# A change to a kernel

A Trainium2 kernel in raw Bass. Each change is traced through the code before it is run; then its result is given, and at the end why.

## The inputs

From the reference program:

~~~python
D_MODEL = 2048
BATCH = 1
SEQ = 128
DEPTH = 1
DEC_BATCH = 1
DEC_SEQ = 512
PAST_LEN = 128
GRID_W = 64
N_HEADS = 12
HEAD_DIM = 128
D_ATTN = N_HEADS * HEAD_DIM
D_SSM = 512
SSM_GROUP = 16
N_GROUPS = D_SSM // SSM_GROUP
STATE_DIM = 64
D_MIX = D_ATTN + D_SSM
D_IN = 3 * D_ATTN + D_SSM
WIN_H = 8
WIN_W = 16
Q_COL_BLOCK = 16
K_COL_BLOCK = 32
N_COL_BLOCKS = GRID_W // Q_COL_BLOCK
CTX_Q_BLOCK = 128
N_EXPERTS = 16
EXPERT_FF = 1024
CAPACITY_FACTOR = 2
EPS = 1e-6
NEG_INF = -1e30
kernel_name = "hymba_natten_s5_ec_diffusion_step"
~~~

The reference program's inputs, by name, type and shape:

~~~text
x_prompt: float32 [1, 128, 2048]
x_sample: float32 [1, 512, 2048]
cache_k: float32 [1, 1, 128, 12, 128]
cache_v: float32 [1, 1, 128, 12, 128]
state_ssm_re: float32 [1, 1, 2, 32, 64]
state_ssm_im: float32 [1, 1, 2, 32, 64]
c: float32 [1, 2048]
c_ctx: float32 [2048]
w_ada: float32 [1, 2048, 12288]
b_ada: float32 [1, 12288]
norm1_g: float32 [1, 2048]
norm2_g: float32 [1, 2048]
w_in: float32 [1, 2048, 5120]
q_norm_g: float32 [1, 128]
k_norm_g: float32 [1, 128]
rel_pos_bias: float32 [1, 12, 15, 31]
ssm_a_re: float32 [1, 2, 32, 64]
ssm_a_im: float32 [1, 2, 32, 64]
ssm_log_dt: float32 [1, 2, 32]
ssm_b_re: float32 [1, 2, 32, 64, 16]
ssm_b_im: float32 [1, 2, 32, 64, 16]
ssm_c_re: float32 [1, 2, 32, 16, 64]
ssm_c_im: float32 [1, 2, 32, 16, 64]
ssm_d: float32 [1, 512]
w_glu: float32 [1, 512, 512]
b_glu: float32 [1, 512]
w_out: float32 [1, 2048, 2048]
w_router: float32 [1, 2048, 16]
w_expert_gate: float32 [1, 16, 2048, 1024]
w_expert_up: float32 [1, 16, 2048, 1024]
w_expert_down: float32 [1, 16, 1024, 2048]
~~~

## The kernel

This version passes the check below. Parts that the changes do not touch are left out, as marked.

~~~python
from contextlib import ExitStack, contextmanager
import math
import numpy as np
import concourse.bass as bass
from concourse import mybir
F32 = mybir.dt.float32
U32 = mybir.dt.uint32
ALU = mybir.AluOpType
ACT = mybir.ActivationFunctionType
AX = mybir.AxisListType.X
P = 128
D = 2048
KT = D // P
N_CTX = 128
N_LAT = 512
TOK = N_CTX + N_LAT
TT = TOK // P
GRID_W = 64
ROWS = N_LAT // GRID_W
HEADS = 12
HD = 128
D_ATTN = HEADS * HD
D_SSM = 512
STATE = 64
SSM_C = 16
MIX_T = (D_ATTN + D_SSM) // P
CHUNKS_M = D_SSM // P
QS = 4
EXPERTS = 16
FF = 1024
CAP_L = 2 * N_LAT // EXPERTS
CAP_C = 2 * N_CTX // EXPERTS
SLOTS = CAP_L + CAP_C
EPS = 1e-6
NEG = -1e30
RPB_W = 31
RPB_H = 15
SPAN = 7 * RPB_W + 32 + 16
RPB_PAD = 16
SEG = 32
NSEG = N_LAT // SEG
BANK = 512
ADA_N = 6 * D // BANK
KEY_START = [0, 64, 192, 256]
VARIANT = [0, 1, 1, 2]
BIAS_OFF = [16, 8, 0]
START = 12
class Chain:
    def __init__(self, eng, sem):
        self.eng, self.sem, self.base, self.k = eng, sem, 0, 0
    def mark(self, ins):
        ins.then_inc(self.sem, 1)
        self.k += 1
    def wait(self):
        self.eng.wait_ge(self.sem, self.base + self.k)
    def link(self, ins):
        self.mark(ins)
        self.wait()
    @contextmanager
    def body(self, i, per):
        start, self.base, self.k = self.base + self.k, self.base + self.k + i * per, 0
        yield
        assert self.k == per, (self.k, per)
        self.base, self.k = start, 0
    def passed(self, n):
        self.base = self.base + n
def trunk_step(nc, t, out):
    ctx = ExitStack()
    with ctx:
        def sb(name, shape, dt=F32):
            return ctx.enter_context(nc.sbuf_tensor(name, shape, dt))
        free = []
        def sem(name):
            return ctx.enter_context(nc.semaphore(name))
        def free_sem(name, start=START):
            s = sem(name)
            free.append((s, start))
            return s
        def apart(eng):
            eng.sem_inc(s_steps, 1)
        mod_d = nc.dram_tensor("mod_rows", (2, 6 * D), F32, kind="Internal").ap()
        h2_d = nc.dram_tensor("h2_rows", (TOK, D), F32, kind="Internal").ap()
        PS = ctx.enter_context(nc.psum_tensor("PS", [P, 8 * BANK], F32))
        def bank(b, n=BANK, at=0):
            return PS[:, b * BANK + at:b * BANK + at + n]
        consts = sb("consts", [P, 352])
        ident, ones = consts[:, 0:128], consts[:, 128:256]
# ... lines 88 to 90 left out
        mixT_ = sb("mixT_", [P, MIX_T * TOK])
# ... lines 92 to 99 left out
        cTv = cT[:, :].rearrange("p (c k) -> p c k", c=2)
# ... lines 101 to 107 left out
        used = [0]
        def at(start):
            used[0] = start
        def take(n, parts=P):
            a = used[0]
            used[0] += n
            assert used[0] <= 31880, used[0]
            return work[0:parts, a:a + n]
# ... lines 116 to 118 left out
        BT = take(2048).rearrange("p (m d c l) -> p m (d c l)", m=4, d=2, c=2)
        CT = take(3072).rearrange("p (m d c l) -> p m d c l", m=4, d=2, c=3)
# ... lines 121 to 130 left out
        cexp = take(2048).rearrange("p (c n) -> p c n", c=2)
        x_in = mixT_[:, 0:D]
        x_n = mixT_[:, D:2 * D]
        bexp = mixT_[:, 4096:4096 + 2048].rearrange("p (c n) -> p c n", c=2)
        bbar = mixT_[:, 6144:6144 + 2048].rearrange("p (c n) -> p c n", c=2)
        bscr = mixT_[:, 8192:8192 + 2048].rearrange("p (c n) -> p c n", c=2)
        at(after_tables)
        w_u = take(2048).rearrange("p (k n) -> p k n", k=KT)
        uT = take(2 * TOK).rearrange("p (d t) -> p d t", d=2)
        BTm = take(512).rearrange("p (d c l) -> p d c l", d=2, c=2)
        CTm = take(768).rearrange("p (d c l) -> p d c l", d=2, c=3)
        E2m = take(512).rearrange("p (c d q s) -> p c d q s", c=2, d=2, q=4)
        E1m = take(256).rearrange("p (c d q s) -> p c d q s", c=2, d=2, q=4)
        lanem = take(24).rearrange("p (n d q) -> p n d q", n=3, d=2)
        finm = take(16).rearrange("p (c d q) -> p c d q", c=2, d=2)
        rot = [take(2 * TOK).rearrange("p (c t) -> p c t", c=2) for _ in range(3)]
        rot_tmp = take(2 * N_LAT).rearrange("p (c t) -> p c t", c=2)
        prod = [take(4 * TOK).rearrange("p (c t) -> p c t", c=4) for _ in range(2)]
        rin = take(2 * TOK).rearrange("p (c t) -> p c t", c=2)
        gsc = take(2 * TOK).rearrange("p (c t) -> p c t", c=2)
        back = mixT_[:, 4 * TOK:8 * TOK].rearrange("p (c t) -> p c t", c=4)
        y_u = mixT_[:, 8 * TOK:9 * TOK]
        w_glu = take(2048).rearrange("p (k n) -> p k n", k=4)
        sig_u = [take(TOK) for _ in range(2)]
        fin_rows = [take(128, 32) for _ in range(2)]
        at(0)
        w_qkv = [take(6144).rearrange("p (k c n) -> p k c n", k=KT, c=3) for _ in range(2)]
        spans = take(HEADS * SPAN).rearrange("p (h s) -> p h s", h=HEADS)
        span = take(SPAN)
        biasm = [take(768).rearrange("p (v n) -> p v n", v=3) for _ in range(2)]
        qT = [take(TOK) for _ in range(2)]
        kT = [take(TOK) for _ in range(2)]
        vS = [take(TOK).rearrange("p (t n) -> p t n", t=TT) for _ in range(2)]
        sq = [take(TOK) for _ in range(2)]
        rstd = take(TOK)
        kc_in = [take(128) for _ in range(2)]
        kcT = [take(128) for _ in range(2)]
# ... lines 168 to 171 left out
        probsT_half = take(2 * P)
        at(0)
        w_out_ring = [take(8192).rearrange("p (k n) -> p k n", k=MIX_T) for _ in range(2)]
        x1 = hT_[:, :].rearrange("p (t d) -> p t d", t=TT)
        scale2 = take(2 * D).rearrange("p (c n) -> p c n", c=2)
        shift2 = take(2 * D).rearrange("p (c n) -> p c n", c=2)
        norm2 = take(D)
        w_r = take(256).rearrange("p (k e) -> p k e", k=KT)
        aff = take(TT * 16).rearrange("p (t e) -> p t e", t=TT)
        stat = take(40).rearrange("p (t n) -> p t n", t=TT)
# ... lines 182 to 196 left out
        RING = 3
# ... lines 198 to 223 left out
        s_ada_mm = free_sem("s_ada_mm")
        s_mod = free_sem("s_mod")
        s_modout = [free_sem(f"s_modout{i}", 16) for i in range(2)]
        s_modrow = sem("s_modrow")
        s_modT = sem("s_modT")
        s_mods = sem("s_mods")
        s_hlat = sem("s_hlat")
        s_hctx = sem("s_hctx")
        s_rows = sem("s_rows")
        s_ract = sem("s_ract")
        s_rdve = sem("s_rdve")
        s_lane = sem("s_lane")
        s_tab = sem("s_tab")
        s_bbar = sem("s_bbar")
        s_bct = sem("s_bct")
        s_bcev = sem("s_bcev")
        s_wu = sem("s_wu")
        s_u = free_sem("s_u")
        s_uev = free_sem("s_uev")
        s_urev = sem("s_urev")
        s_smcopy = sem("s_smcopy")
        s_bu = sem("s_bu")
        s_rmul = free_sem("s_rmul")
        s_rot = sem("s_rot")
        s_radd = sem("s_radd")
        s_scan = free_sem("s_scan")
        s_back = free_sem("s_back")
        s_backp = free_sem("s_backp")
        s_y = free_sem("s_y")
        s_yu = free_sem("s_yu")
        s_g = free_sem("s_g")
        s_finT = sem("s_finT")
        s_finout = sem("s_finout")
        s_wglu = sem("s_wglu")
        s_glu = sem("s_glu")
        s_sig = sem("s_sig")
# ... lines 260 to 292 left out
        s_n2rows = sem("s_n2rows")
        s_ss2 = free_sem("s_ss2")
        s_h2 = sem("s_h2")
        s_x1out = sem("s_x1out")
        s_h2out = [sem(f"s_h2out{i}") for i in range(2)]
        s_h2T = sem("s_h2T")
        s_h2Tev = sem("s_h2Tev")
        s_logit = sem("s_logit")
        s_nmx = sem("s_nmx")
        s_eaff = sem("s_eaff")
        s_aff = sem("s_aff")
        s_affT = sem("s_affT")
        s_affev = sem("s_affev")
        s_top = sem("s_top")
        s_topT = sem("s_topT")
        s_slot = sem("s_slot")
        s_gate2 = sem("s_gate2")
        s_w = [sem(f"s_w{i}") for i in range(RING)]
        s_row = sem("s_row")
        s_gath = [sem(f"s_gath{i}") for i in range(2)]
        s_xsT = sem("s_xsT")
        s_xsev = sem("s_xsev")
        s_gu = free_sem("s_gu")
        s_sg = sem("s_sg")
        s_hh = free_sem("s_hh")
        s_hhT = free_sem("s_hhT")
        s_hhev = sem("s_hhev")
        s_dn = free_sem("s_dn")
        s_ye = free_sem("s_ye")
        s_scat = sem("s_scat")
        s_added = free_sem("s_added")
        s_cload = sem("s_cload")
        s_xss = sem("s_xss")
        s_finm = free_sem("s_finm")
        s_fin = sem("s_fin")
        s_epool = sem("s_epool")
        s_dve = sem("s_dve")
        s_pool = sem("s_pool")
        s_x1sq = sem("s_x1sq")
        s_biased = sem("s_biased")
        s_rsum = sem("s_rsum")
        s_rstd = sem("s_rstd")
        s_h2m = sem("s_h2m")
        y_out, new_k, new_v, st_re, st_im = (out[n] for n in ("y", "new_k", "new_v", "st_re", "st_im"))
        w_in_v = t["w_in"].rearrange("(k p) n -> p k n", p=P)
        w_ada_v = t["w_ada"].rearrange("(k p) n -> p k n", p=P)
        w_out_v = t["w_out"].rearrange("(k p) n -> p k n", p=P)
        w_gate_v = t["w_gate"].rearrange("e (k p) n -> p e k n", p=P)
        w_up_v = t["w_up"].rearrange("e (k p) n -> p e k n", p=P)
        w_down_v = t["w_down"].rearrange("e (k p) n -> p e k n", p=P)
        def windows(a):
            if a == 4:
                return [(64, TT - 1, 0, P)]
            first = KEY_START[a]
            if first % P == 0:
                local = [(64, first // P, 0, P), (64 + P, first // P + 1, 0, P)]
            else:
                return [(0, first // P, 64, P), (P, first // P + 1, 0, P), (64 + 256, None, 0, P),
                        (2 * P, first // P + 2, 0, 64)]
            return local + [(64 + 256, None, 0, P)]
        def min_heads(n):
            return min(n, HEADS) if isinstance(n, int) else n
        def heads_in_turn(eng, step):
            step(0, 0, 0, None)
            with eng.Fori(0, HEADS // 2 - 1) as i:
                step(2 * i + 1, 1, i, 2 * i)
                step(2 * i + 2, 0, i + 1, 2 * i + 1)
            step(HEADS - 1, 1, HEADS // 2 - 1, HEADS - 2)
            step(None, 0, None, HEADS - 1)
        block = ctx.enter_context(nc.Block())
        @block.sync
        def _(sp):
            for s, n in free:
                sp.sem_inc(s, n)
            sp.dma_start(consts[:, :], t["consts"]).then_inc(s_const, 16)
            with sp.Fori(0, TT) as i:
                sp.wait_ge(s_xn, START + i)
                apart(sp)
                sp.dma_start(x_in, t["x"][bass.ds(i * P, P), :]).then_inc(s_x, 16)
            with sp.Fori(0, ADA_N // 2) as i:
                for s in range(2):
                    n = 2 * i + s
                    sp.wait_ge(s_ada_mm, START + n - 1)
                    apart(sp)
                    sp.wait_ge(s_mod, START + n - 1)
                    apart(sp)
                    sp.dma_start(w_ada_ring[s], w_ada_v[:, :, bass.ds(n * BANK, BANK)]).then_inc(s_ada[s], 16)
                    sp.dma_start(b_ada_ring[s], t["b_ada"][:, bass.ds(n * BANK, BANK)].to_broadcast([2, BANK]))\
                        .then_inc(s_ada[s], 16)
            for s in range(2):
                sp.wait_ge(s_modout[s], 16 + 16 * (ADA_N // 2))
            for c in range(2):
                sp.dma_start(modrow[c * 32:(c + 1) * 32, :], mod_d[c, 0:2 * D].rearrange("(r n) -> r n", n=P))\
                    .then_inc(s_modrow, 16)
            sp.wait_ge(s_bct, 8)
            sp.wait_ge(s_modT, 1)
            sp.dma_start(w_glu, t["w_glu"].rearrange("(k p) n -> p k n", p=P)).then_inc(s_wglu, 16)
            with sp.Fori(0, CHUNKS_M) as m:
                sp.wait_ge(s_u, START + m)
                apart(sp)
                sp.dma_start(w_u, w_in_v[:, :, bass.ds(m * P + 3 * D_ATTN, P)]).then_inc(s_wu, 16)
            sp.wait_ge(s_mixu, 4)
            sp.wait_ge(s_finout, 32)
            for qc in range(16):
                src = bass.AP(t["rpb"].tensor, qc, [[RPB_W, 8], [RPB_W * RPB_H, HEADS], [1, SPAN]])
                sp.dma_start(spans[qc * 8:(qc + 1) * 8, :, :], src).then_inc(s_span, 16)
            with sp.Fori(0, HEADS // 2) as i:
                for s in range(2):
                    h = 2 * i + s
                    sp.wait_ge(s_vmm, START + 2 * h - 2)
                    apart(sp)
                    for j in range(3):
                        sp.dma_start(w_qkv[s][:, :, j, :], w_in_v[:, :, bass.ds(h * P + j * D_ATTN, P)])\
                            .then_inc(s_wqkv[s], 16)
                    sp.wait_ge(s_kcT, START + h - 1)
                    apart(sp)
                    sp.wait_ge(s_pv, START + 5 * h - 5)
                    apart(sp)
                    sp.dma_start(kc_in[s], t["cache_k"][:, bass.ds(h * P, P)]).then_inc(s_cache[s], 16)
                    sp.dma_start(vc[s], t["cache_v"][:, bass.ds(h * P, P)]).then_inc(s_cache[s], 16)
            sp.wait_ge(s_pv, START + 5 * HEADS)
            sp.wait_ge(s_o, START + 5 * HEADS)
            for s in range(2):
                sp.wait_ge(s_kvout[s], 32 + 32 * (HEADS // 2))
            sp.dma_start(x1, t["x"].rearrange("(t p) d -> p t d", p=P)).then_inc(s_xre, 16)
            with sp.Fori(0, 2) as i:
                for s in range(2):
                    n = 2 * i + s
                    sp.wait_ge(s_omm, START + 5 * n - 5)
                    apart(sp)
                    sp.dma_start(w_out_ring[s], w_out_v[:, :, bass.ds(n * BANK, BANK)]).then_inc(s_wout[s], 16)
                    sp.wait_ge(s_x1, START + 5 * n - 5)
                    apart(sp)
                    for c in range(2):
                        sp.dma_start(gate1[s][:, c, :],
# ... lines 428 to 438 left out
            with sp.Fori(0, EXPERTS) as e:
                for j in range(6):
# ... lines 441 to 449 left out
                    else:
                        src = w_down_v[:, bass.ds(e, 1), :, (j - 4) * 1024:(j - 3) * 1024]
                        dst = w_ring[j % RING].rearrange("p (k n) -> p k n", k=8)
                    sp.dma_start(dst, src.rearrange("p e k n -> p (e k) n")).then_inc(s_w[j % RING], 16)
            sp.wait_ge(s_scat, 16 * EXPERTS)
        @block.scalar
        def _(act):
# ... lines 457 to 460 left out
            for dst, name in ((r_are, "a_re"), (r_aim, "a_im"), (r_h0r, "h0_re"), (r_h0i, "h0_im")):
                act.dma_start(dst, t[name]).then_inc(s_rows, 16)
            act.wait_ge(s_bzero, 2)
            for c, name in enumerate(("b_re", "b_im")):
# ... lines 465 to 484 left out
            act.activation(r_tmp[7], r_tmp[5], ACT.Sin).then_inc(s_ract, 1)
            with act.Fori(0, TT) as i:
                act.wait_ge(s_x, 16 * (i + 1))
                act.wait_ge(s_xt, START + 4 * i)
                act.activation(x_n, x_in, ACT.Square, accum_out=small[:, 0:1]).then_inc(s_xsum, 1)
                act.wait_ge(s_xsum, i + 1)
                act.wait_ge(s_eps, 1)
                act.activation(small[:, 1:2], small[:, 0:1], ACT.Sqrt, bias=eps[:, :], scale=1 / D).then_inc(s_xss, 1)
                for b in range(4):
                    act.wait_ge(s_xt, START + 4 * i + b + 1)
                    act.activation(hT[:, 4 * b:4 * b + 4, bass.ds(i * P, P)], bank(4 + b).rearrange("p (k t) -> p k t", k=4),
                                   ACT.Copy).then_inc(s_xev, 1)
            with act.Fori(0, ADA_N // 2) as i:
                for s in range(2):
                    act.wait_ge(s_mod, START + 2 * i + s + 1)
                    act.dma_start(mod_d[:, bass.ds((2 * i + s) * BANK, BANK)], mod_ring[s]).then_inc(s_modout[s], 16)
            for n in range(4):
                act.wait_ge(s_bct, n + 1)
                c, d = n // 2, n % 2
                dst = BT.rearrange("p m (d c l) -> p d c m l", d=2, c=2)[:, d, c]
                act.activation(dst, bank(4 + n).rearrange("p (m l) -> p m l", m=4), ACT.Copy).then_inc(s_bcev, 1)
            for n in range(4):
                act.wait_ge(s_bct, 4 + n + 1)
                c, d = n // 2, n % 2
                src = bank(n).rearrange("p (m l) -> p m l", m=4)
                if c == 0:
                    act.activation(CT[:, :, d, 0, :], src, ACT.Copy)
                act.activation(CT[:, :, d, c + 1, :], src, ACT.Copy, scale=-1.0).then_inc(s_bcev, 1)
            act.wait_ge(s_bcev, 8)
            act.wait_ge(s_mods, 1)
            act.wait_ge(s_xev, START + 4 * TT)
            for k in range(KT):
                act.activation(hT[:, k, N_LAT:TOK], hT[:, k, N_LAT:TOK], ACT.Identity, bias=shift1[:, k:k + 1],
                               scale=scale1[:, k:k + 1]).then_inc(s_hctx, 1)
            act.wait_ge(s_tab, 1)
            with act.Fori(0, CHUNKS_M) as m:
                act.wait_ge(s_y, START + 8 * m)
                act.wait_ge(s_back, START + 8 * m)
                act.wait_ge(s_backp, START + 8 * m)
                act.wait_ge(s_finm, START + 8 * m)
                one = [(BTm.rearrange("p d c l -> p (d c l)"), BT[:, bass.ds(m, 1), :].rearrange("p m l -> p (m l)")),
                       (CTm.rearrange("p d c l -> p (d c l)"),
                        CT.rearrange("p m d c l -> p m (d c l)")[:, bass.ds(m, 1), :].rearrange("p m l -> p (m l)"))]
                for dst, src in ((E2m, E2), (E1m, E1)):
                    src = src.rearrange("p c (d m q) s -> p (c d) m (q s)", d=2, m=4)[:, :, bass.ds(m, 1), :]
                    one.append((dst.rearrange("p c d q s -> p (c d) (q s)"), src.rearrange("p a m n -> p a (m n)")))
                for n, which in enumerate((0, 5, 6)):
                    src = lanev[:, which, :].rearrange("p (d m q) -> p d m q", d=2, m=4)[:, :, bass.ds(m, 1), :]
                    one.append((lanem[:, n], src.rearrange("p d m q -> p d (m q)")))
                for dst, src in one:
                    act.activation(dst, src, ACT.Copy).then_inc(s_smcopy, 1)
                act.wait_ge(s_u, START + m + 1)
                act.wait_ge(s_yu, START + m)
                act.activation(uT[:, 0, 0:N_LAT].rearrange("p (r c) -> p r c", r=ROWS),
                               bank(6).rearrange("p (c r) -> p r c", r=ROWS), ACT.Copy).then_inc(s_uev, 1)
                act.activation(uT[:, 0, N_LAT:TOK], bank(7, N_CTX), ACT.Copy).then_inc(s_uev, 1)
                act.wait_ge(s_yu, START + m + 1)
                act.activation(gT[:, bass.ds(m, 1), :].rearrange("p m t -> p (m t)"), y_u, ACT.Gelu_apprx_tanh)\
                    .then_inc(s_g, 1)
            act.wait_ge(s_finT, 1)
            for c in range(2):
                act.activation(fin_rows[c], bank(6, P, P * c)[0:32, :], ACT.Copy).then_inc(s_sig, 1)
            act.wait_ge(s_sig, 2)
            act.dma_start(st_re, fin_rows[0]).then_inc(s_finout, 16)
            act.dma_start(st_im, fin_rows[1]).then_inc(s_finout, 16)
            for mo in range(4):
                act.wait_ge(s_glu, mo + 1)
                if mo >= 2:
                    act.wait_ge(s_mixu, mo - 1)
                act.activation(sig_u[mo % 2], bank(2 * (mo % 2), TOK), ACT.Sigmoid, bias=b_glu_c[:, mo:mo + 1])\
                    .then_inc(s_sig, 1)
            def slot(g, gs, k):
# ... lines 557 to 565 left out
                if 1 <= k < 6:
# ... lines 567 to 570 left out
                    if w == 4 * P:
                        act.activation(probsT_half[64:P, 0:P], bank(7, P)[64:P, :], ACT.Copy)
                        act.activation(probsT_half[0:64, P:2 * P], bank(7, P, 3 * P)[0:64, :], ACT.Copy)
                        act.activation(probsT[:, 0:2 * P], bank(7, 2 * P, P), ACT.Copy).then_inc(s_pTev, 1)
                    else:
                        act.activation(probsT[:, 0:w], bank(7, w), ACT.Copy).then_inc(s_pTev, 1)
            def root(h, which):
                act.wait_ge(s_ss, START + 2 * h + which + 1)
                act.activation(rstd, bank(4, TOK), ACT.Sqrt, bias=eps[:, :], scale=1 / HD).then_inc(s_root, 1)
            def step(h, s, pair, g):
# ... lines 581 to 589 left out
                act.wait_ge(s_kcT, START + h + 1)
                act.activation(kcT[s], bank(5, P), ACT.Copy).then_inc(s_kcev, 1)
                act.wait_ge(s_kmm, h + 1)
                act.activation(sq[1], bank(2 - 2 * s, TOK), ACT.Square).then_inc(s_sq, 1)
# ... lines 594 to 600 left out
                act.wait_ge(s_knT, h + 1)
                act.activation(knat[s], bank(5, P), ACT.Copy).then_inc(s_knev, 1)
                act.wait_ge(s_knev, START + h + 1)
                act.dma_start(new_k[:, bass.ds(h * P, P)], knat[s]).then_inc(s_kvout[s], 16)
                slot(g, gs, 3)
                slot(g, gs, 4)
                act.wait_ge(s_vmm, START + 2 * h + 1)
                act.wait_ge(s_pv, START + 5 * h - 5)
                act.activation(vS[s][:, 0:4, :].rearrange("p t n -> p (t n)"), bank(2 * s), ACT.Copy).then_inc(s_vev, 1)
                slot(g, gs, 5)
                act.wait_ge(s_vmm, START + 2 * h + 2)
                act.activation(vS[s][:, 4, :], bank(2 * s + 1, P), ACT.Copy).then_inc(s_vev, 1)
                act.wait_ge(s_vev, START + 2 * h + 2)
                act.dma_start(new_v[:, bass.ds(h * P, P)], vS[s][:, 4, :]).then_inc(s_kvout[s], 16)
                slot(g, gs, 6)
            act.wait_ge(s_padz, 1)
            heads_in_turn(act, step)
            with act.Fori(0, 2) as i:
                for s in range(2):
                    n = 2 * i + s
                    for tt in range(TT):
                        act.wait_ge(s_x1, START + 5 * n + tt + 1)
                        act.wait_ge(s_ss2, START + 5 * n + tt)
                        act.activation(junk, x1[:, tt, bass.ds(n * BANK, BANK)], ACT.Square,
                                       accum_out=ssq[:, tt, bass.ds(n, 1)]).then_inc(s_ss2, 1)
            for tt in range(TT):
                act.wait_ge(s_ssum, tt + 1)
# ... lines 628 to 643 left out
            act.wait_ge(s_logit, TT)
            act.dma_start(gate2[0:CAP_L, :], mod_d[1:2, 5 * D:6 * D].to_broadcast([CAP_L, D])).then_inc(s_gate2, 16)
            act.dma_start(gate2[CAP_L:SLOTS, :], mod_d[0:1, 5 * D:6 * D].to_broadcast([CAP_C, D])).then_inc(s_gate2, 16)
            def tokens_out(e, s):
                for b in range(4):
                    act.wait_ge(s_xsT, 4 * e + b + 1)
                    act.activation(xsT[s][:, 4 * b:4 * b + 4, :].rearrange("p k s -> p (k s)"),
                                   bank(5 - b % 2, 4 * SLOTS), ACT.Copy).then_inc(s_xsev, 1)
            def hidden_out(e, f):
                act.wait_ge(s_hhT, START + 2 * e + f + 1)
                act.activation(actT[:, 4 * f:4 * f + 4, :].rearrange("p k s -> p (k s)"), bank(4 + f, 4 * SLOTS), ACT.Copy)\
                    .then_inc(s_hhev, 1)
            def expert(e, s, last=False):
                for f in range(2):
                    act.wait_ge(s_gu, START + 4 * e + 2 * f + 1)
                    act.wait_ge(s_hh, START + 2 * e)
                    act.activation(act_g[:, f * BANK:(f + 1) * BANK], bank(2 * f)[0:SLOTS, :], ACT.Silu).then_inc(s_sg, 1)
                act.wait_ge(s_dn, START + 4 * e)
                hidden_out(e, 0)
                if not last:
                    tokens_out(e + 1, 1 - s)
                hidden_out(e, 1)
            act.wait_ge(s_x1out, 16 * TT)
            tokens_out(0, 0)
            with act.Fori(0, EXPERTS // 2 - 1) as i:
                expert(2 * i, 0)
                expert(2 * i + 1, 1)
            expert(EXPERTS - 2, 0)
            expert(EXPERTS - 1, 1, last=True)
        @block.tensor
        def _(pe):
            def turn(dst, src, parts=P):
                return pe.transpose(dst, src, ident[0:parts, 0:parts])
            pe.wait_ge(s_const, 16)
            pe.wait_ge(s_small, 96)
# ... lines 679 to 681 left out
            pe.wait_ge(s_rdve, 3)
            for n, src in enumerate((r_tmp[2], r_tmp[7], r_tmp[6], r_tmp[10], r_tmp[11], r_h0r, r_h0i)):
                last = turn(bank(1, 32, 32 * n), src, 32)
            last.then_inc(s_lane, 1)
            with pe.Fori(0, TT) as i:
                pe.wait_ge(s_xn, START + i + 1)
                for b in range(4):
                    pe.wait_ge(s_xev, START + 4 * i)
                    for k in range(4):
                        last = turn(bank(4 + b, P, k * P), x_n[:, (4 * b + k) * P:(4 * b + k + 1) * P])
                    last.then_inc(s_xt, 1)
            pe.wait_ge(s_ct, 1)
            with pe.Fori(0, ADA_N // 2) as i:
                for s in range(2):
                    pe.wait_ge(s_ada[s], 32 * (i + 1))
                    pe.wait_ge(s_mod, START + 2 * i + s - 1)
                    for k in range(KT):
                        last = pe.matmul(bank(2 + s)[0:2, :], cTv[:, :, k], w_ada_ring[s][:, k, :],
                                         start=(k == 0), stop=(k == KT - 1))
                    last.then_inc(s_ada_mm, 1)
            pe.wait_ge(s_bbar, 1)
            pe.wait_ge(s_xev, START + 4 * TT)
            for n in range(4):
                c, d = n // 2, n % 2
                for m in range(4):
                    last = turn(bank(4 + n, P, m * P), bbar[:, c, (d * 4 + m) * P:(d * 4 + m + 1) * P])
                last.then_inc(s_bct, 1)
            pe.wait_ge(s_cload, 256)
            pe.wait_ge(s_mod, START + ADA_N)
            pe.wait_ge(s_pcol, 2)
            for n in range(4):
                c, d = n // 2, n % 2
                for m in range(4):
                    last = turn(bank(n, P, m * P), cexp[:, c, (d * 4 + m) * P:(d * 4 + m + 1) * P])
                last.then_inc(s_bct, 1)
            pe.wait_ge(s_modrow, 32)
            pe.wait_ge(s_bcev, 4)
            turn(bank(4, 64), modrow, 64).then_inc(s_modT, 1)
            def bu(m, j):
                q, d = j // 2, j % 2
                pe.wait_ge(s_rmul, START + 8 * m + j)
                rows = slice(32 * q, 32 * q + 32)
                for c in range(2):
                    for col, n in ((0, N_LAT), (N_LAT, N_CTX)):
                        last = pe.matmul(bank(2 * c, n, col), BTm[rows, d, c, :], uT[rows, d, col:col + n],
                                         start=True, stop=True)
                last.then_inc(s_bu, 1)
            def y(m, j):
                q, d = j // 2, j % 2
                pe.wait_ge(s_back, START + 8 * m + j + 1)
                pe.wait_ge(s_backp, START + 8 * m + j + 1)
                if j == 0:
                    pe.wait_ge(s_yu, START + m)
                for col, n in ((0, N_LAT), (N_LAT, N_CTX)):
                    for x, kind in enumerate((0, 1, 2, 2)):
                        last = pe.matmul(bank(4, n, col)[32 * q:32 * q + 32, :], CTm[:, d, kind, 32 * q:32 * q + 32],
                                         back[:, x, col:col + n], start=(d == 0 and x == 0), stop=(d == 1 and x == 3))
                last.then_inc(s_y, 1)
            with pe.Fori(0, CHUNKS_M) as m:
                pe.wait_ge(s_wu, 16 * (m + 1))
                pe.wait_ge(s_uev, START + 2 * m)
                pe.wait_ge(s_bcev, 8)
                for col, n, ready in ((0, N_LAT, s_hlat), (N_LAT, N_CTX, s_hctx)):
                    for k in range(KT):
                        pe.wait_ge(ready, k + 1)
                        last = pe.matmul(bank(6, n, col), w_u[:, k, :], hT[:, k, col:col + n], start=(k == 0),
                                         stop=(k == KT - 1))
                last.then_inc(s_u, 1)
                pe.wait_ge(s_smcopy, 7 * (m + 1))
                pe.wait_ge(s_uev, START + 2 * (m + 1))
                pe.wait_ge(s_urev, m + 1)
                bu(m, 0)
                for j in range(8):
                    if j < 7:
                        bu(m, j + 1)
                    y(m, j)
            pe.wait_ge(s_fin, CHUNKS_M)
            for c in range(2):
                last = turn(bank(6, P, P * c)[0:32, :], fin[:, 32 * c:32 * c + 32])
            last.then_inc(s_finT, 1)
            pe.wait_ge(s_wglu, 16)
            pe.wait_ge(s_g, START + CHUNKS_M)
            for mo in range(4):
                if mo >= 2:
                    pe.wait_ge(s_sig, 2 + mo - 1)
                for col, n in ((0, N_LAT), (N_LAT, N_CTX)):
                    for mk in range(4):
                        last = pe.matmul(bank(2 * (mo % 2), n, col), w_glu[:, mk, mo * P:(mo + 1) * P],
                                         gT[:, mk, col:col + n], start=(mk == 0), stop=(mk == 3))
                last.then_inc(s_glu, 1)
            def slot(g, gs, k):
                if g is None:
                    return
                if k < 5:
# ... lines 776 to 782 left out
                    if k < 4:
                        pe.matmul(bank(6, 256), q, kT[gs][:, KEY_START[k]:KEY_START[k] + 256], start=True, stop=True)
                        pe.matmul(bank(6, P, 256), q, kcT[gs], start=True, stop=True).then_inc(s_sc, 1)
                    else:
                        pe.matmul(bank(6, P), q, kT[gs][:, N_LAT:TOK], start=True, stop=True).then_inc(s_sc, 1)
                if 1 <= k < 6:
                    n = 5 * g + k - 1
# ... lines 790 to 814 left out
            def values(h, s, tile):
                if tile == 0:
                    pe.wait_ge(s_qn, h + 1)
                for k in range(KT):
                    last = pe.matmul(bank(2 * s, P, tile * P), hT[:, k, tile * P:(tile + 1) * P], w_qkv[s][:, k, 2, :],
                                     start=(k == 0), stop=(k == KT - 1))
                if tile >= 3:
                    last.then_inc(s_vmm, 1)
# ... lines 823 to 906 left out
            turn(bank(0, 16, 16)[0:SLOTS, :], top_f, 16).then_inc(s_topT, 1)
            def turn_tokens(e, s, landed, first=False):
                pe.wait_ge(s_gath[s], landed)
                for b in range(4):
                    if b == 1 and not first:
                        pe.wait_ge(s_hhev, 2 * e - 1)
                    if b >= 2:
                        pe.wait_ge(s_xsev, 4 * e + b - 1)
                    for k in range(4):
                        last = turn(bank(5 - b % 2, SLOTS, k * SLOTS), xs[s][:, (4 * b + k) * P:(4 * b + k + 1) * P], SLOTS)
                    last.then_inc(s_xsT, 1)
            def turn_hidden(e, f):
                pe.wait_ge(s_hh, START + 2 * e + f + 1)
                for k in range(4):
                    last = turn(bank(4 + f, SLOTS, k * SLOTS), act_h[:, (4 * f + k) * P:(4 * f + k + 1) * P], SLOTS)
                last.then_inc(s_hhT, 1)
            def expert(e, s, pair, last_one=False):
                pe.wait_ge(s_xsev, 4 * e + 4)
                for j in range(4):
# ... lines 926 to 954 left out
        def _(dve):
            ch = Chain(dve, s_dve)
            TT_, TS_, STT = dve.tensor_tensor, dve.tensor_scalar, dve.scalar_tensor_tensor
# ... lines 958 to 974 left out
            MAGIC = 1.5 * 2.0 ** 23
# ... lines 976 to 998 left out
            ch.link(TT_(r[8], r[8], r_aim, ALU.mult))
            ch.mark(TT_(r[10], r[10], r[13], ALU.add))
            ch.link(TT_(r[11], r[11], r[8], ALU.subtract))
            ch.mark(TT_(r[10], r[10], r[12], ALU.mult))
            TT_(r[11], r[11], r[12], ALU.mult).then_inc(s_rdve, 1)
            dve.wait_ge(s_lane, 1)
            dve.tensor_copy(lane[:, :], bank(1, 224)).then_inc(s_pcol, 1)
            with dve.Fori(0, TT) as i, ch.body(i, 1):
                dve.wait_ge(s_xss, i + 1)
                ch.link(dve.reciprocal(small[:, 9:10], small[:, 1:2]))
                TS_(x_n, x_in, small[:, 9:10], None, ALU.mult).then_inc(s_xn, 1)
            ch.passed(TT)
            with dve.Fori(0, ADA_N // 2) as i:
                for s in range(2):
                    dve.wait_ge(s_ada_mm, START + 2 * i + s + 1)
                    dve.wait_ge(s_modout[s], 16 + 16 * i)
                    TT_(mod_ring[s], bank(2 + s)[0:2, :], b_ada_ring[s], ALU.add).then_inc(s_mod, 1)
            dve.wait_ge(s_modT, 1)
            for c in range(2):
                ch.mark(STT(scale1[:, c * 16:c * 16 + 16], bank(4, 16, c * 32 + 16), 1.0, norm1_c, ALU.add, ALU.mult))
                last = dve.tensor_copy(shift1[:, c * 16:c * 16 + 16], bank(4, 16, c * 32))
                if c == 0:
                    ch.mark(last)
            last.then_inc(s_mods, 1)
            ch.wait()
            dve.wait_ge(s_mods, 1)
            dve.wait_ge(s_xev, START + 4 * TT)
            for k in range(KT):
                TS_(hT[:, k, 0:N_LAT], hT[:, k, 0:N_LAT], scale1[:, 16 + k:17 + k], shift1[:, 16 + k:17 + k], ALU.mult,
                    ALU.add).then_inc(s_hlat, 1)
            def rotate_in(m, j):
                dve.wait_ge(s_rot, 8 * m + j + 1)
                dve.wait_ge(s_bu, 8 * m + j + 1)
                R = rot[j % 3]
                for x, (src, ph) in enumerate(((0, 0), (2, 1), (2, 0), (0, 1))):
                    last = TT_(prod[j % 2][:, x], bank(src, TOK), R[:, ph], ALU.mult)
                last.then_inc(s_rmul, 1)
# ... lines 1036 to 1065 left out
            with dve.Fori(0, CHUNKS_M) as m, ch.body(m, 18):
# ... lines 1067 to 1081 left out
                dve.wait_ge(s_g, START + m)
                STT(y_u, uT[:, 0, :], ssm_d_c[:, bass.ds(m, 1)], bank(4, TOK), ALU.mult, ALU.add).then_inc(s_yu, 1)
            ch.passed(18 * CHUNKS_M)
            ch.link(dve.tensor_copy(small[:, 8:9], fin[:, 0:1]))
            dve.sem_inc(s_fin, CHUNKS_M)
            for mo in range(4):
                dve.wait_ge(s_sig, 2 + mo + 1)
                dve.wait_ge(s_g, START + CHUNKS_M)
                ch.mark(TT_(mixT[:, HEADS + mo, 0:N_LAT].rearrange("p (c r) -> p r c", r=ROWS),
                            gT[:, mo, 0:N_LAT].rearrange("p (r c) -> p r c", r=ROWS),
# ... lines 1092 to 1098 left out
            def slot(g, gs, k):
                if g is None:
                    return
                if k < 5:
# ... lines 1103 to 1105 left out
                    if k < 4:
                        dve.wait_ge(s_biasm, START + g + 1)
                        TT_(bank(6, 256), bank(6, 256), biasm[gs][:, VARIANT[k], :], ALU.add).then_inc(s_biased, 1)
                        dve.wait_ge(s_biased, 4 * g + k + 1)
                    dve.tensor_reduce(small[:, 2 + b:3 + b], bank(6, w), AX, ALU.max, negate=True).then_inc(s_mx, 1)
                if k >= 2:
                    a, n = k - 2, 5 * g + k - 2
# ... lines 1113 to 1115 left out
                if k < 5:
# ... lines 1117 to 1119 left out
                    TS_(probs[b][:, 64:64 + w], probs[b][:, 64:64 + w], small[:, 6 + b:7 + b], None, ALU.mult)\
                        .then_inc(s_pn, 1)
            def normed(h, s, which, dst, src, gain, done):
                dve.wait_ge(s_root, START + 2 * h + which + 1)
                dve.reciprocal(rstd, rstd).then_inc(s_rstd, 1)
                dve.wait_ge(s_rstd, 2 * h + which + 1)
                STT(dst, bank(src, TOK), gain, rstd, ALU.mult, ALU.mult).then_inc(done, 1)
            def step(h, s, pair, g):
                gs = 1 - s
                if h is None:
                    for k in range(7):
                        slot(g, gs, k)
                    return
                slot(g, gs, 0)
                normed(h, s, 0, qT[s], 2 * s, q_gain[:, :], s_qn)
                slot(g, gs, 1)
                normed(h, s, 1, kT[s], 2 - 2 * s, k_gain, s_kn)
                for k in range(2, 7):
                    slot(g, gs, k)
# ... lines 1139 to 1155 left out
            def norm(tt):
                c = 0 if tt < 4 else 1
                dve.wait_ge(s_nroot, tt + 1)
                ch.link(dve.reciprocal(stat[:, tt, 1:2], stat[:, tt, 5:6]))
                if tt >= 2:
                    dve.wait_ge(s_h2out[tt % 2], 16 * (tt // 2))
                    dve.wait_ge(s_h2T, 4 * (tt - 1))
                STT(h2[tt % 2], x1[:, tt, :], stat[:, tt, 1:2], scale2[:, c, :], ALU.mult, ALU.mult).then_inc(s_h2m, 1)
            def route(tt):
                dve.wait_ge(s_logit, tt + 1)
                dve.tensor_reduce(stat[:, tt, 2:3], bank(4 + tt % 2, 16), AX, ALU.max, negate=True).then_inc(s_nmx, 1)
                dve.wait_ge(s_eaff, tt + 1)
                ch.link(dve.reciprocal(stat[:, tt, 4:5], stat[:, tt, 3:4]))
                TS_(aff[:, tt, :], aff[:, tt, :], stat[:, tt, 4:5], None, ALU.mult).then_inc(s_aff, 1)
# ... lines 1170 to 1196 left out
            def expert(e, s):
                for f in range(2):
# ... lines 1199 to 1201 left out
                    cols = slice(f * BANK, (f + 1) * BANK)
                    TT_(act_h[:, cols], bank(2 * f + 1)[0:SLOTS, :], act_g[:, cols], ALU.mult).then_inc(s_hh, 1)
                dve.wait_ge(s_added, START + e)
                for j in range(4):
# ... lines 1206 to 1213 left out
        def _(pool):
            ch = Chain(pool, s_pool)
            TT_ = pool.tensor_tensor
            pool.memset(mixT_[:, 4096:4096 + 2048], 0.0).then_inc(s_bzero, 1)
            pool.memset(cexp.rearrange("p c n -> p (c n)"), 0.0).then_inc(s_bzero, 1)
            def complex_product(re, im, a, b, scratch):
                t0, t1 = scratch
                ch.mark(TT_(t0, a[0], b[0], ALU.mult))
                ch.link(TT_(t1, a[1], b[1], ALU.mult))
                ch.link(TT_(re, t0, t1, ALU.subtract))
                ch.mark(TT_(t0, a[0], b[1], ALU.mult))
                ch.link(TT_(t1, a[1], b[0], ALU.mult))
                ch.link(TT_(im, t0, t1, ALU.add))
            pool.wait_ge(s_bload, 64)
            pool.wait_ge(s_pcol, 2)
            def spread(x):
                return x.rearrange("p (t n) -> p t n", t=32)
# ... lines 1231 to 1255 left out
            def table(m, j):
# ... lines 1257 to 1262 left out
                R = rot[j % 3]
                e1 = [E1m[:, c, d, q, :].unsqueeze(2).to_broadcast([P, NSEG, SEG]) for c in range(2)]
                e2 = [E2m[:, c, d, q, :].unsqueeze(1).to_broadcast([P, NSEG, SEG]) for c in range(2)]
                def grid(x):
                    return x[:, 0:N_LAT].rearrange("p (a s) -> p a s", a=NSEG)
# ... lines 1268 to 1275 left out
            def add_parts(m, j):
                n = 8 * m + j
                pool.wait_ge(s_rmul, START + n + 1)
                apart(pool)
                pool.wait_ge(s_scan, START + n)
                apart(pool)
                pr = prod[j % 2]
                ch.mark(TT_(rin[:, 0], pr[:, 0], pr[:, 1], ALU.add))
                TT_(rin[:, 1], pr[:, 2], pr[:, 3], ALU.subtract).then_inc(s_radd, 1)
# ... lines 1285 to 1336 left out
            def gather(e, s):
                if not isinstance(e, int) or e > 1:
                    pool.wait_ge(s_scat, 16 * e - 16)
                    apart(pool)
                    pool.wait_ge(s_xsT, 4 * e - 4)
                    apart(pool)
                pool.tensor_copy(row_now[s], slot_row[:, bass.ds(e, 1)] if not isinstance(e, int) else
                                 slot_row[:, e:e + 1]).then_inc(s_row, 1)
                pool.wait_ge(s_row, e + 1)
                apart(pool)
                pool.indirect_dma_start(xs[s], None, h2_d, bass.IndirectOffsetOnAxis(ap=row_now[s], axis=0))\
                    .then_inc(s_gath[s], 16)
            def scatter(e, s):
                if not isinstance(e, int) or e > 0:
                    pool.wait_ge(s_scat, 16 * e)
                    apart(pool)
                pool.sem_inc(s_added, 1)
                pool.wait_ge(s_ye, START + 4 * e + 4)
                apart(pool)
                pool.indirect_dma_start(y_out, bass.IndirectOffsetOnAxis(ap=row_now[s], axis=0), y_e[s], None,
                                        compute_op=ALU.add).then_inc(s_scat, 16)
# ... lines 1358 to 1372 left out
def kernel(**inputs):
# ... lines 1374 to 1403 left out
    t = {n: nc.dram_tensor(f"in_{n}", v.shape, _mybir.dt.from_np(v.dtype), kind="ExternalInput").ap()
         for n, v in arrays.items()}
    shapes = {"y": (TOK, D), "new_k": (P, D_ATTN), "new_v": (P, D_ATTN), "st_re": (32, P), "st_im": (32, P)}
    out = {n: nc.dram_tensor(f"out_{n}", s, F32, kind="ExternalOutput").ap() for n, s in shapes.items()}
# ... lines 1408 to 1415 left out
~~~

## The check

Each version is built for the chip and then run in the instruction-level simulator with its race detector on. The run must end, and the outputs must be finite and agree with the reference within bounds. A version can fail by a data race, a semaphore race, a deadlock, NaN or inf, wrong values, a read of memory that it has not written, or a refusal by the build. The simulator fills memory that was never written with NaN and refuses most reads of bytes that still belong to an earlier tile.

## Change 1, to the kernel above

~~~diff
--- before.py
+++ after.py
@@ -40,7 +40,8 @@
 SEG = 32
 NSEG = N_LAT // SEG
 BANK = 512
-ADA_N = 6 * D // BANK
+ADA_MIX = 2 * D // BANK
+ADA_LATE = 4 * D // (8 * CHUNKS_M)
 KEY_START = [0, 64, 192, 256]
 VARIANT = [0, 1, 1, 2]
 BIAS_OFF = [16, 8, 0]
@@ -150,9 +151,15 @@
         gsc = take(2 * TOK).rearrange("p (c t) -> p c t", c=2)
         back = mixT_[:, 4 * TOK:8 * TOK].rearrange("p (c t) -> p c t", c=4)
         y_u = mixT_[:, 8 * TOK:9 * TOK]
+        fin_rows = [take(128, 32) for _ in range(2)]
+        b_late = [take(ADA_LATE, 1) for _ in range(2)]
+        row_late = [take(ADA_LATE, 2) for _ in range(2)]
+        before_late = used[0]
+        w_late = [x.rearrange("p (k n) -> p k n", k=KT)
+                  for x in (mixT_[:, 9 * TOK:9 * TOK + KT * ADA_LATE], take(KT * ADA_LATE))]
+        at(before_late)
         w_glu = take(2048).rearrange("p (k n) -> p k n", k=4)
         sig_u = [take(TOK) for _ in range(2)]
-        fin_rows = [take(128, 32) for _ in range(2)]
         at(0)
         w_qkv = [take(6144).rearrange("p (k c n) -> p k c n", k=KT, c=3) for _ in range(2)]
         spans = take(HEADS * SPAN).rearrange("p (h s) -> p h s", h=HEADS)
@@ -238,6 +245,10 @@
         s_bct = sem("s_bct")
         s_bcev = sem("s_bcev")
         s_wu = sem("s_wu")
+        s_late = [sem(f"s_late{i}") for i in range(2)]
+        s_late_mm = free_sem("s_late_mm")
+        s_late_row = free_sem("s_late_row")
+        s_late_out = [free_sem(f"s_late_out{i}", 16) for i in range(2)]
         s_u = free_sem("s_u")
         s_uev = free_sem("s_uev")
         s_urev = sem("s_urev")
@@ -302,7 +313,6 @@
         s_eaff = sem("s_eaff")
         s_aff = sem("s_aff")
         s_affT = sem("s_affT")
-        s_affev = sem("s_affev")
         s_top = sem("s_top")
         s_topT = sem("s_topT")
         s_slot = sem("s_slot")
@@ -325,10 +335,8 @@
         s_xss = sem("s_xss")
         s_finm = free_sem("s_finm")
         s_fin = sem("s_fin")
-        s_epool = sem("s_epool")
         s_dve = sem("s_dve")
         s_pool = sem("s_pool")
-        s_x1sq = sem("s_x1sq")
         s_biased = sem("s_biased")
         s_rsum = sem("s_rsum")
         s_rstd = sem("s_rstd")
@@ -369,7 +377,7 @@
                 sp.wait_ge(s_xn, START + i)
                 apart(sp)
                 sp.dma_start(x_in, t["x"][bass.ds(i * P, P), :]).then_inc(s_x, 16)
-            with sp.Fori(0, ADA_N // 2) as i:
+            with sp.Fori(0, ADA_MIX // 2) as i:
                 for s in range(2):
                     n = 2 * i + s
                     sp.wait_ge(s_ada_mm, START + n - 1)
@@ -380,19 +388,29 @@
                     sp.dma_start(b_ada_ring[s], t["b_ada"][:, bass.ds(n * BANK, BANK)].to_broadcast([2, BANK]))\
                         .then_inc(s_ada[s], 16)
             for s in range(2):
-                sp.wait_ge(s_modout[s], 16 + 16 * (ADA_N // 2))
+                sp.wait_ge(s_modout[s], 16 + 16 * (ADA_MIX // 2))
             for c in range(2):
                 sp.dma_start(modrow[c * 32:(c + 1) * 32, :], mod_d[c, 0:2 * D].rearrange("(r n) -> r n", n=P))\
                     .then_inc(s_modrow, 16)
             sp.wait_ge(s_bct, 8)
             sp.wait_ge(s_modT, 1)
-            sp.dma_start(w_glu, t["w_glu"].rearrange("(k p) n -> p k n", p=P)).then_inc(s_wglu, 16)
+            sp.wait_ge(s_tab, 1)
             with sp.Fori(0, CHUNKS_M) as m:
                 sp.wait_ge(s_u, START + m)
                 apart(sp)
                 sp.dma_start(w_u, w_in_v[:, :, bass.ds(m * P + 3 * D_ATTN, P)]).then_inc(s_wu, 16)
+                for j in range(8):
+                    sp.wait_ge(s_late_mm, START + 8 * m + j - 1)
+                    apart(sp)
+                    cols = bass.ds(m * (8 * ADA_LATE) + (2 * D + j * ADA_LATE), ADA_LATE)
+                    sp.dma_start(w_late[j % 2], w_ada_v[:, :, cols]).then_inc(s_late[j % 2], 16)
+                    sp.dma_start(b_late[j % 2], t["b_ada"][:, cols]).then_inc(s_late[j % 2], 16)
+            sp.wait_ge(s_late_mm, START + 8 * CHUNKS_M)
+            sp.dma_start(w_glu, t["w_glu"].rearrange("(k p) n -> p k n", p=P)).then_inc(s_wglu, 16)
             sp.wait_ge(s_mixu, 4)
             sp.wait_ge(s_finout, 32)
+            for s in range(2):
+                sp.wait_ge(s_late_out[s], 16 + 16 * (4 * CHUNKS_M))
             for qc in range(16):
                 src = bass.AP(t["rpb"].tensor, qc, [[RPB_W, 8], [RPB_W * RPB_H, HEADS], [1, SPAN]])
                 sp.dma_start(spans[qc * 8:(qc + 1) * 8, :, :], src).then_inc(s_span, 16)
@@ -494,7 +512,7 @@
                     act.wait_ge(s_xt, START + 4 * i + b + 1)
                     act.activation(hT[:, 4 * b:4 * b + 4, bass.ds(i * P, P)], bank(4 + b).rearrange("p (k t) -> p k t", k=4),
                                    ACT.Copy).then_inc(s_xev, 1)
-            with act.Fori(0, ADA_N // 2) as i:
+            with act.Fori(0, ADA_MIX // 2) as i:
                 for s in range(2):
                     act.wait_ge(s_mod, START + 2 * i + s + 1)
                     act.dma_start(mod_d[:, bass.ds((2 * i + s) * BANK, BANK)], mod_ring[s]).then_inc(s_modout[s], 16)
@@ -538,6 +556,13 @@
                 act.activation(uT[:, 0, 0:N_LAT].rearrange("p (r c) -> p r c", r=ROWS),
                                bank(6).rearrange("p (c r) -> p r c", r=ROWS), ACT.Copy).then_inc(s_uev, 1)
                 act.activation(uT[:, 0, N_LAT:TOK], bank(7, N_CTX), ACT.Copy).then_inc(s_uev, 1)
+                for j in range(8):
+                    act.wait_ge(s_late_mm, START + 8 * m + j + 1)
+                    act.wait_ge(s_late_out[j % 2], 16 + 16 * (4 * m + j // 2))
+                    act.activation(row_late[j % 2], bank(6 + j % 2, ADA_LATE)[0:2, :], ACT.Copy).then_inc(s_late_row, 1)
+                    act.wait_ge(s_late_row, START + 8 * m + j + 1)
+                    act.dma_start(mod_d[:, bass.ds(m * (8 * ADA_LATE) + (2 * D + j * ADA_LATE), ADA_LATE)], row_late[j % 2])\
+                        .then_inc(s_late_out[j % 2], 16)
                 act.wait_ge(s_yu, START + m + 1)
                 act.activation(gT[:, bass.ds(m, 1), :].rearrange("p m t -> p (m t)"), y_u, ACT.Gelu_apprx_tanh)\
                     .then_inc(s_g, 1)
@@ -691,7 +716,7 @@
                         last = turn(bank(4 + b, P, k * P), x_n[:, (4 * b + k) * P:(4 * b + k + 1) * P])
                     last.then_inc(s_xt, 1)
             pe.wait_ge(s_ct, 1)
-            with pe.Fori(0, ADA_N // 2) as i:
+            with pe.Fori(0, ADA_MIX // 2) as i:
                 for s in range(2):
                     pe.wait_ge(s_ada[s], 32 * (i + 1))
                     pe.wait_ge(s_mod, START + 2 * i + s - 1)
@@ -707,7 +732,7 @@
                     last = turn(bank(4 + n, P, m * P), bbar[:, c, (d * 4 + m) * P:(d * 4 + m + 1) * P])
                 last.then_inc(s_bct, 1)
             pe.wait_ge(s_cload, 256)
-            pe.wait_ge(s_mod, START + ADA_N)
+            pe.wait_ge(s_mod, START + ADA_MIX)
             pe.wait_ge(s_pcol, 2)
             for n in range(4):
                 c, d = n // 2, n % 2
@@ -737,9 +762,17 @@
                         last = pe.matmul(bank(4, n, col)[32 * q:32 * q + 32, :], CTm[:, d, kind, 32 * q:32 * q + 32],
                                          back[:, x, col:col + n], start=(d == 0 and x == 0), stop=(d == 1 and x == 3))
                 last.then_inc(s_y, 1)
+            def late_rows(m, j):
+                pe.wait_ge(s_late[j % 2], 32 * (4 * m + j // 2 + 1))
+                pe.wait_ge(s_late_row, START + 8 * m + j - 1)
+                dst = bank(6 + j % 2, ADA_LATE)[0:2, :]
+                for k in range(KT):
+                    pe.matmul(dst, cTv[:, :, k], w_late[j % 2][:, k, :], start=(k == 0), stop=False)
+                pe.matmul(dst, ones[0:1, 0:2], b_late[j % 2], start=False, stop=True).then_inc(s_late_mm, 1)
             with pe.Fori(0, CHUNKS_M) as m:
                 pe.wait_ge(s_wu, 16 * (m + 1))
                 pe.wait_ge(s_uev, START + 2 * m)
+                pe.wait_ge(s_late_row, START + 8 * m)
                 pe.wait_ge(s_bcev, 8)
                 for col, n, ready in ((0, N_LAT, s_hlat), (N_LAT, N_CTX, s_hctx)):
                     for k in range(KT):
@@ -754,8 +787,10 @@
                 for j in range(8):
                     if j < 7:
                         bu(m, j + 1)
+                    late_rows(m, j)
                     y(m, j)
             pe.wait_ge(s_fin, CHUNKS_M)
+            pe.wait_ge(s_late_row, START + 8 * CHUNKS_M)
             for c in range(2):
                 last = turn(bank(6, P, P * c)[0:32, :], fin[:, 32 * c:32 * c + 32])
             last.then_inc(s_finT, 1)
@@ -1008,7 +1043,7 @@
                 ch.link(dve.reciprocal(small[:, 9:10], small[:, 1:2]))
                 TS_(x_n, x_in, small[:, 9:10], None, ALU.mult).then_inc(s_xn, 1)
             ch.passed(TT)
-            with dve.Fori(0, ADA_N // 2) as i:
+            with dve.Fori(0, ADA_MIX // 2) as i:
                 for s in range(2):
                     dve.wait_ge(s_ada_mm, START + 2 * i + s + 1)
                     dve.wait_ge(s_modout[s], 16 + 16 * i)
~~~

### Trace

1. The diff, hunk by hunk.
- Constants: `ADA_N` (24) goes; `ADA_MIX` = 4096/512 = 8 and `ADA_LATE` = 8192/32 = 256 arrive.
- Layout: `fin_rows` moves ahead of `w_glu`; `b_late`, `row_late`, `w_late` are new; `w_glu` and `sig_u` overlay `w_late[1]`.
- Semaphores: `s_late[2]`, `s_late_mm`, `s_late_row`, `s_late_out[2]` are added; `s_affev`, `s_epool`, `s_x1sq` are dropped.
- Sync: the ada loop makes 4 trips; an `s_tab` wait is added; each chunk makes 8 late loads; `w_glu` loads after the chunks; there are final `s_late_out` waits.
- Scalar: the ada loop is shortened; 8 row copies and 8 DMAs to `mod_d` are added per chunk.
- Tensor: the ada loop is shortened; `late_rows` is added on banks 6 and 7, with extra waits before the u matmuls and the fin transposes.
- Vector: the ada loop is shortened.

2. Coverage of the modulation rows. The early loop covers n = 0..7, columns 0..4095. `modrow` reads `mod_d[c, 0:2 * D]`, which is the same range. The wait `16 + 16 * (ADA_MIX // 2)` = 80 equals the start of 16 plus four DMAs per slot. Late columns are `m * 2048 + 4096 + 256 * j`: m=0,j=0 gives 4096..4351; m=1,j=3 gives 6912..7167; m=3,j=7 gives 12032..12287. All 6·D columns are written exactly once. `s_mod` reaches START + 8 and the tensor engine waits for START + ADA_MIX. This closes.

3. Space. `mixT_` has 16·640 = 10240 columns, and `w_late[0]` takes 5760..9855, inside it. In `work`, the takes from `after_tables` through `gsc` sum to 17960. Adding 256 + 512 + 512 + 4096 gives 23336, so `after_tables` may be at most 8544. BT and CT take 5120; E2 and E1, scaled from their per-chunk copies, take 2048 and 1024, in all 8192. The rest of the table region is left out, so the total cannot be formed. The remaining slack for it is 352 columns, a residual risk of refusal.

4. Who else owns the bytes of `w_late[0]`? `bexp` (4096..6143), `bbar` (6144..8191) and `bscr` (8192..10239) overlap it. The tensor engine's reads of `bbar` end before `s_bct` is 4, and Sync waits for 8. The pool's scratch work is covered by the added `sp.wait_ge(s_tab, 1)`, as far as printed lines show. `back` ends at 5120 and `y_u` at 5760, so neither overlaps.
On the far side, the `mixT` rows HEADS+mo start at 7680. Vector writes them after `s_sig` 3, which follows `s_glu` 1, and that follows every `late_rows` on the in-order tensor queue and `pe.wait_ge(s_late_row, START + 8 * CHUNKS_M)`. No race.

5. `w_late[1]` against `w_glu` and `sig_u`. The `w_glu` load follows `sp.wait_ge(s_late_mm, START + 8 * CHUNKS_M)`, and the increment sits on the last matmul of the group, so all reads are finished. `sig_u` is written only after `s_glu`, later still. `fin_rows` overlaps neither. Does the `w_ada_ring` or r scratch, whose place is left out, live under `w_late[1]` or `b_late`? Its ada users finish before `s_bct` 8, and its table users before `s_tab`. Closed on the printed waits.

6. Load ring. For n = 8m + j Sync waits `START + n - 1`, so products 0..n-2 are complete when slot n%2 is refilled. n=0: 12 ≥ 11. n=1: 12 ≥ 12. n=2 needs 13, product 0. n=31 needs 42, product 29. The tensor engine waits `32 * (4m + j//2 + 1)`: n=0 needs 32, the two DMAs; m=2,j=5 needs 352 = 11 pairs; n=31 needs 512 = 16 pairs. Can a later pair's early increments fill an earlier count, as the Trainium skill's DMA page warns for two DMAs in flight on one semaphore? The next pair on that slot starts only after the product that waited for the full count, and both DMAs of one pair are awaited together. Closed.

7. PSUM use. `late_rows` n waits `s_late_row` at START + n - 1, so copies 0..n-2 are done and bank 6 + n%2 is free. The scalar engine may still read the other bank, which the PSUM page allows. `bu` uses banks 0..3 and `y` banks 4 and 5. The u matmuls of chunk m use 6 and 7 and wait for both `s_uev` at START + 2m and `s_late_row` at START + 8m. The first late product of chunk m comes after waits for `s_uev` at START + 2(m+1) and `s_urev` at m + 1, so readers of u are gone. The fin transposes into bank 6 wait for all 32 copies. No collision.

8. Accumulation. Does a late `start=True` disturb an open y group? A y group stays open from d=0 to d=1 in banks 4 and 5. The PSUM page limits the clear to the output's bank and written quadrants, so banks 6 and 7 do not touch it. In the late group, k=0 starts, k=1..15 accumulate, and the bias product ends it.

9. Operands. `cTv[:, :, k]` is [128, 2] and `w_late[..][:, k, :]` [128, 256], output [2, 256] at partition 0: within one bank. The bias product takes `ones[0:1, 0:2]` and `b_late` [1, 256], both at partition 0, contraction 1, adding the bias to both rows. `ones` lands by `s_const` and `cT` by `s_ct`. The scalar engine writes `row_late` [2, 256] from PSUM and issues the DMA from SBUF, matching the `mod_d` slice.

10. Output ring. Scalar waits `16 + 16 * (4m + j//2)`: n=0 sees 16; m=1,j=2 needs 96, the five prior DMAs of slot 0; n=31 needs 256, fifteen. Only one DMA per slot is in flight. The copy is complete before its DMA by the wait on `s_late_row` at START + n + 1. Sync ends on 272 = 16 + 16·16 before issuing spans and w_qkv. Later readers of late columns, such as `gate1` and `gate2`, descend from that point, so DRAM reads follow landed writes.

11. Is there a waiting cycle? Scalar now blocks in chunk m until product 8m+7. That product needs `bu(m, 7)` and y(m, 6), which need Vector and Pool work. Their printed dependence on Scalar in chunk m is `s_smcopy` and `s_uev`, given before the block, and `s_g` at START + m, given by chunk m-1. Product n+2 needs copy n+1 or earlier only, which Scalar makes in order. Sync loads w_u(m+1) after pair 8m+7, whose wait is product 8m+6; tensor does not need it before ending chunk m. `s_tab` is a pool result already awaited by Scalar before its chunks, and nothing printed makes it depend on `w_glu` or `w_u`. The bodies of `table`, `scan` and `rotate_back` are partly left out and are not judged. No cycle appears.

12. Dropped names. No printed line uses `s_affev`, `s_epool`, `s_x1sq` or `ADA_N` after the change. Semaphores rise by a net three; the Trainium skill gives 256 and the left-out declarations prevent a total. Sync places `apart(sp)` after its new waits inside `sp.Fori`, like its other waits inside `sp.Fori`.

13. Weighing. No certain fault was found. The residual risks are the unseen table space and build resources. The riskiest new access is `w_late[0]` under the old `bbar`/`bscr` and the later `mixT` rows, closed by Sync's waits for `s_bct` 8 and `s_tab`, and by `s_glu` and `s_sig`. The forecast is that the version passes.

Verdict before the run: it passes the check (chance of passing: 82 in 100).

### Result

The version passed the check.

## Why change 1 passed

A near version failed with a data race:

~~~text
PsumBankConflict: PSUM bank conflict (core 0): PE WRITE(PS) and the earlier Activation READ(PS) both use PSUM bank 6, partitions 0-31, and nothing orders them: the earlier instruction is Activation instruction #200 and engine PE is only synchronized with Activation instructions through #198.
Prior Instruction I-823 : ACT Activation wait:S[s_late_out0]>=R[Activation_tmp_820] out=[dt.float32@work_set+26920:[[31880, 2], [1, 256]]] in=[dt.float32@PS_set+3072:[[4096, 2], [1, 256]], 0, 1, 0] func=ActivationFunctionType.Copy  update:S[s_late_row]++1
[cut]
~~~

From that version to this one:

~~~diff
--- before.py
+++ after.py
@@ -791,4 +791,5 @@
                     y(m, j)
             pe.wait_ge(s_fin, CHUNKS_M)
+            pe.wait_ge(s_late_row, START + 8 * CHUNKS_M)
             for c in range(2):
                 last = turn(bank(6, P, P * c)[0:32, :], fin[:, 32 * c:32 * c + 32])
~~~

The easiest place to break is where bank 6 changes owner after the last chunk. Product n waits only for `START + 8 * m + j - 1` copies, so product 31 proves that copies 0 to 29 are done. Copy 30 still reads bank 6 and copy 31 bank 7. `pe.wait_ge(s_fin, CHUNKS_M)` does not cover them: it is Vector's signal, and Vector's printed last-chunk wait, `s_g` at `START + m`, is given by the chunk before. The Gelu that follows the copies is awaited by the tensor engine only after the fin transposes. `pe.wait_ge(s_late_row, START + 8 * CHUNKS_M)` requires all 32 copies.

The near version differs only by that wait. Its message shows an Activation copy from bank 6 (`PS_set+3072` = 6 · 512) into `work_set+26920`, updating `s_late_row`, against a PE write on partitions 0-31, with PE synchronized only through #198 and the read being #200. The pair is likely copy 30 (m=3, j=6) and the first fin transpose, which writes `bank(6, P, P * c)[0:32, :]`. The message gives the rule. The PSUM skill page agrees: two engines on one bank and quadrant at once raise `PSUM_COLLISION`, even on disjoint columns. The near version on a chip: not run.

The trace in hindsight. Step 7 decided it: "The fin transposes into bank 6 wait for all 32 copies".

Step 11 has two false counts. "Product n+2 needs copy n+1 or earlier": its wait is START + n + 1, so copy n is the last one needed. "whose wait is product 8m+6": the wait START + 8m + 6 covers products through 8m+5. Both true values are looser, so the absence of a cycle stands.

Step 3's open space doubt settles. `row_late[0]` sits at 26920, and 17960 + 256 + 512 lie before it, so `after_tables` is 8192 and the late takes end at 31528 of 31880. The pass also settles, for the simulator only, the doubts that steps 4, 5 and 11 left on unseen table and scan lines.

To carry over. When a new producer and reader alternate over PSUM banks with a wait that lags two behind, check that the next user of those banks after the loop waits for the last read of each bank it uses, not only for another engine's end-of-loop signal that does not cover those reads.
